# A change to a kernel

A Trainium2 kernel in raw Bass. Each change is traced through the code before it is run; then its result is given, and at the end why.

## The inputs

From the reference program:

~~~python
D_MODEL = 1024
BATCH = 1
SEQ = 256
DEPTH = 1
HEAD_DIM = 64
BLK = 128
NEG_INF = -1e30
SWA_WINDOW = 128
A_Q_HEADS = 4
A_KV_HEADS = 2
A_GROUP = A_Q_HEADS // A_KV_HEADS
A_COLS = (A_Q_HEADS + 2 * A_KV_HEADS) * HEAD_DIM
DILATED_PAIRS = ((128, 1), (512, 4), (2048, 16))
B_N_GROUPS = len(DILATED_PAIRS)
B_HEADS_PER_GROUP = 4
B_HEADS = B_N_GROUPS * B_HEADS_PER_GROUP
B_COLS = 3 * B_HEADS * HEAD_DIM
SEQ_ALIGN = BLK * max(d for _, d in DILATED_PAIRS)
C_HEADS = 8
C_NOPE = 64
C_ROPE = 32
C_V = 64
Q_LORA = 256
KV_LORA = 128
ROPE_THETA = 10000.0
C_COLS = Q_LORA + KV_LORA + C_ROPE
N_IN = A_COLS + B_COLS + C_COLS
D_MIX = A_Q_HEADS * HEAD_DIM + B_HEADS_PER_GROUP * HEAD_DIM + C_HEADS * C_V
N_BUCKETS = 32
MAX_DISTANCE = 2048
N_BIAS_HEADS = A_Q_HEADS + B_HEADS
N_GROUPS = 4
EXPERTS_PER_GROUP = 8
N_EXPERTS = N_GROUPS * EXPERTS_PER_GROUP
TOP_K = 2
D_EXPERT = 256
ROW_BLK = 256
DEEPNORM_ALPHA = (2 * DEPTH) ** 0.25
DEEPNORM_BETA = (8 * DEPTH) ** -0.25
def setup_inputs(seed=0):
    out = dict(first_inputs(seed))
    for name, value in second_inputs(seed + 1).items():
        if name != "x":
            out[name + "_2"] = value
    return out
def setup_inputs(seed=0):
    import zlib
    import numpy as np
    out = dict(_drawn_inputs(seed))
    spreads = {}
    factors = {'sinks': 7.357,
     'rel_bias': 2.99,
     'mla_q_norm': 4.641,
     'b_route_group': 4.45,
     'gqa_q_norm_2': 8.0,
     'gqa_k_norm_2': 8.0,
     'mem_norm_2': 8.0,
     'diff_lambda_2': 2.882,
     'diff_subln_2': 8.0,
     'b_route_expert': 2.982}
    for name, (base, spread) in spreads.items():
        noise = np.random.default_rng([zlib.crc32(name.encode()), seed]).standard_normal(out[name].shape)
        drawn = base * np.exp(spread * noise) if base else spread * noise
        out[name] = __import__('jax').numpy.asarray(drawn.astype(out[name].dtype))
    for name, factor in factors.items():
        out[name] = (out[name] * factor).astype(out[name].dtype)
    return out
~~~

## The kernel

This version passes the check below. Parts that the changes do not touch are left out, as marked.

~~~python
import math
from contextlib import ExitStack
import numpy as np
import concourse.bass as bass
from concourse import mybir
F32 = mybir.dt.float32
BF16 = mybir.dt.bfloat16
F32R = mybir.dt.float32r
I32 = mybir.dt.int32
ALU = mybir.AluOpType
ACT = mybir.ActivationFunctionType
X = mybir.AxisListType.X
P = 128
T = 256
D = 1024
KC = D // P
COLS = 256
SLOT = KC * COLS
RING = 12
NEG = -1.0e30
LOW = -3.0e38
HD = 64
# ... lines 23 to 29 left out
BIAS_HEADS = A_HEADS + B_HEADS * B_GROUPS
VALS = 3 * P - 1
GROUPS, PER_GROUP = 4, 8
EXPERTS = GROUPS * PER_GROUP
# ... lines 34 to 36 left out
AT_ONCE = 4
PLACES = P // AT_ONCE
BUNCHES = EXPERTS // AT_ONCE
ROUNDS = T // PLACES
ABSENT = -1024.0
# ... lines 42 to 45 left out
GATE_TILES = (9, 10, 11, 17, 18, 19, 22, 23)
# ... lines 47 to 128 left out
PIECES = {f"bunch{b}_{k}": 2 for b in range(BUNCHES) for k in range(GATE_UP)}
def slot_of(n):
    if n < FIRST_EXPERT:
        return n % MIXERS_RING
    return EXPERT_SLOTS[n - FIRST_EXPERT] if n < FIRST2 else (n - FIRST2) % MIXERS_RING
def bunch_item(b, j):
# ... lines 135 to 141 stand in the diff
    jobs = [("xt", k) for k in range(4)] + [("bias",), ("cnat", 0), ("cnat", 1), ("vec",)]
    jobs += [("tile1", n) for n in range(4)]
    jobs += [("ct",), ("tile1", 4), ("ckt",), ("avn",), ("cq", 0, 0), ("cq", 0, 1), ("cq", 1, 0), ("cq", 1, 1)]
    jobs += [("tile1", 5)] + [("ck", k) for k in range(4)] + [("cv", 0), ("cv", 1)]
    jobs += [("tile1", 10)] + [("cqt", k) for k in range(4)] + [("tile1", 11)]
    turns.append((jobs, None))
# ... lines 148 to 152 left out
    for n, s in enumerate(steps):
        turns.append((fill[n:n + 1], s))
    for h in range(B_HEADS):
# ... lines 156 to 162 stand in the diff
        turned = [[("xt2", l, tt, half) for half in range(2)] for tt in range(2)]
        if l == 0:
            jobs = [("mk", l, 0), ("mk", l, 1), ("mv", l, 0)] + turned[0] + turned[1] + [("mv", l, 1)]
        else:
            jobs = turned[0] + [("mk", l, 0)] + turned[1] + [("mk", l, 1)]
        for n in range(6):
            jobs.append(("tile2", l, n))
# ... lines 170 to 175 left out
        before, behind = ([[] for _ in range(len(steps) + 2)] for _ in range(2))
# ... lines 177 to 195 left out
JOBS = [job for jobs, _ in TURNS for job in jobs]
JOB = {job: n for n, job in enumerate(JOBS)}
BY_DVE = [job[0] in TAKEN_BY_DVE for job in JOBS]
def taken(n):
    return sum(BY_DVE[m] == BY_DVE[n] for m in range(n + 1))
# ... lines 201 to 212 left out
    for n, (kind, l, h) in enumerate(STEPS):
# ... lines 214 to 227 left out
    kind = job[0]
# ... lines 229 to 237 left out
    if kind in ("mk", "mv"):
# ... lines 239 to 250 left out
OF_TILES, OF_ITEMS = ("tile1", "tile2"), ("bv", "y1", "y2")
SPLITS = []
# ... lines 253 to 264 left out
    before = [UNIT_OWNER[u - UNITS] for u, owner in enumerate(UNIT_OWNER) if owner == split and u >= UNITS]
# ... lines 266 to 288 left out
MIX_PARTS = [[(4, 8), (0, 3), (3, 4)]] + [[(0, 7), (7, 8)]] * LAYERS
# ... lines 290 to 293 left out
def build(nc, ins, out):
    ctx = ExitStack()
    with ctx:
        def sb(name, shape, dt=F32):
            return ctx.enter_context(nc.sbuf_tensor(name, shape, dt))
        def sem(name):
            return ctx.enter_context(nc.semaphore(name))
# ... lines 301 to 317 left out
        bias = sb("bias", [P, BIAS_HEADS * T])
        probs = sb("probs", [P, 2 * 1152])
# ... lines 320 to 327 left out
        router = router_w[:, :].rearrange("p (k n) -> p k n", k=KC)
        flags = sb("flags", [P, 2 * (ROUNDS - 1) * BUNCHES + 2], I32)
        psum = ctx.enter_context(nc.psum_tensor("psum", [P, 8, 512], F32))
        def bank(n):
            return psum[:, n, :]
        def c_(name):
            a, b = CONST[name]
            return const[:, a:b]
        ident, swap, headsum, before = c_("ident"), c_("swap"), c_("headsum"), c_("before")
        slots = ring[:, :].rearrange("p (s k n) -> p s k n", s=RING, k=KC)
        x2 = x_nat[:, :].rearrange("p (t d) -> p t d", t=2)
        x4 = x_nat[:, :].rearrange("p (t k q) -> p t k q", t=2, k=KC)
        xT3 = xT[:, :].rearrange("p (k t) -> p k t", k=KC)
        y_nat = tiles[:, 0:2048].rearrange("p (t d) -> p t d", t=2)
        xT_1 = k_c[:, :].rearrange("p (k t) -> p k t", k=KC)
        mix3 = mixT[:, :].rearrange("p (k t) -> p k t", k=KC)
        a_high3, x_low3, mix_low3 = (a[:, :].rearrange("p (k t) -> p k t", k=KC) for a in (a_high, x_low, mix_low))
        def split_of(n):
            wide = P if SPLITS[n][0] in OF_TILES else COLS
# ... lines 347 to 380 left out
        places4 = tiles[:, 0:256].rearrange("p (t e s) -> p t e s", t=2, e=AT_ONCE)
        places2 = tiles[:, 0:256].rearrange("p (t s) -> p t s", t=2)
        weighed4 = tiles[:, 256:512].rearrange("p (t e s) -> p t e s", t=2, e=AT_ONCE)
# ... lines 384 to 398 left out
        x4 = x_nat[:, :].rearrange("p (t k q) -> p t k q", t=2, k=KC)
        used = [0]
        def col(n, rows_=P):
            a = used[0]
            used[0] += n
            assert used[0] <= 256
# ... lines 405 to 411 stand in the diff
        mem_sq, mem_rs = col(2), col(2)
        x_sq, x_rs = col(2), col(2)
        y_sq, y_ms, y_rs = col(8), col(2), col(2)
        lam_s, lam_e, neg_lam = col(4), col(4), col(2)
        lam_p = v_nat[:, 1024:1280]
        sub_g = col(2)
# ... lines 418 to 431 left out
        def rcol(n):
            a = rt[0]
# ... lines 434 to 440 stand in the diff
        e_mx1, e_mx2, e_t, e_x, w_1, w_2 = rcol(2), rcol(2), rcol(2), rcol(2), rcol(2), rcol(2)
        chosen, gates, rank = rcol(64), rcol(64), rcol(64)
        cnt_b, more_f, scan = rcol(BUNCHES), rcol(56), rcol(56)
        any_more = rcol(1)
        ones = rcol(P)
        rank3 = rank.rearrange("p (t e) -> p t e", t=2)
        gates3 = gates.rearrange("p (t e) -> p t e", t=2)
        chosen3 = chosen.rearrange("p (t e) -> p t e", t=2)
# ... lines 449 to 451 left out
        loaded = [sem(f"loaded{s}") for s in range(EXPERT_RING)]
        x_in, const_in, vec_in, small_in = sem("x_in"), sem("const_in"), sem("vec_in"), sem("small_in")
        const_rest_in = sem("const_rest_in")
        ln1_in, ln2_in, post_in = sem("ln1_in"), sem("ln2_in"), sem("post_in")
        table_in, bias_out, bias_in, mem_in = sem("table_in"), sem("bias_out"), sem("bias_in"), sem("mem_in")
        bias_b_in = sem("bias_b_in")
        p_ready = sem("p_ready")
        p_act, p_dve = sem("p_act"), sem("p_dve")
        setup = sem("setup")
        c_sums, c_rstd, c_scaled = sem("c_sums"), sem("c_rstd"), sem("c_scaled")
        qc_roped, kc_roped = sem("qc_roped"), sem("kc_roped")
        scores, maxed, exped = sem("scores"), sem("maxed"), sem("exped")
        normed, turned, turned_out = sem("normed"), sem("turned"), sem("turned_out")
        o_ready, o_out = sem("o_ready"), sem("o_out")
        mem_sum, mem_scaled = sem("mem_sum"), sem("mem_scaled")
        mem_turned, memT_out = sem("mem_turned"), sem("memT_out")
# ... lines 468 to 473 stand in the diff
        gu_ready, gate_exped, hidden_done = sem("gu_ready"), sem("gate_exped"), sem("hidden_done")
        hT_ready, hT_out = sem("hT_ready"), sem("hT_out")
        y_ready, y0_out, y1_out, summed = sem("y_ready"), sem("y0_out"), sem("y1_out"), sem("summed")
        more_in, more_down_in, more_used = sem("more_in"), sem("more_down_in"), sem("more_used")
        moe_done = sem("moe_done")
        x_scaled = sem("x_scaled")
        y_sum, y_rstd, x_done = sem("y_sum"), sem("y_rstd"), sem("x_done")
        lam_sum, lam_exp = sem("lam_sum"), sem("lam_exp")
        sigmoid = sem("sigmoid")
        roped, squared, gate_silu, gated = sem("roped"), sem("squared"), sem("gate_silu"), sem("gated")
        o_squared, sub_done, k_copied = sem("o_squared"), sem("sub_done"), sem("k_copied")
        router_in, latent_in = sem("router_in"), sem("latent_in")
        highs, lows = sem("highs"), sem("lows")
        x_highs, x_lows, mix_highs, mix_lows = sem("x_highs"), sem("x_lows"), sem("mix_highs"), sem("mix_lows")
        act_chain, dve_chain, moe_chain = sem("act_chain"), sem("dve_chain"), sem("moe_chain")
        stored = sem("stored")
        def rope_nth(l, n):
            order = [j[2] for j in JOBS if j[0] == "swap" and j[1] == l]
            return l * len(order) + order.index(n) + 1
        def silu_nth(l, n):
            order = [j[2] for j in JOBS if j[0] == "tile2" and j[1] == l and j[2] in GATE_TILES]
            return l * len(order) + order.index(n) + 1
        def hsq_nth(l, n):
            order = [j[2] for j in JOBS if j[0] == "hsq" and j[1] == l]
# ... lines 498 to 500 left out
        def _(sp):
# ... lines 502 to 531 left out
            def used_up(n):
                if n in LAST_SPLIT:
                    sp.wait_ge(lows, LAST_SPLIT[n] + 1)
                else:
                    sp.wait_ge(p_ready, LAST_JOB[ITEMS[n]] + 1)
# ... lines 537 to 543 left out
            def free_for_experts(n):
# ... lines 545 to 550 left out
                elif k < RING - 1:
                    owners = {UNIT_OWNER[u] for u in range(units_before(OPENING[1])) if u % UNITS // 2 == (k - 5) % 3}
                    sp.wait_ge(p_ready, max(max(users(n)) for n in owners) + 1)
# ... lines 554 to 558 left out
                    sp.wait_ge(maxed, STEP[("B", 0, B_HEADS - 1)] + 1)
                elif k == PROBS_T:
                    sp.wait_ge(o_ready, LAST_OUT_1)
# ... lines 562 to 568 stand in the diff
                free_for_experts(n)
                b, j = divmod(n - FIRST_EXPERT, PER_BUNCH)
                e = b * AT_ONCE + j % AT_ONCE
                to = expert_slot(n)
                if j < GATE_UP:
                    half = j // AT_ONCE
# ... lines 575 to 581 left out
            sp.dma_start(ident, ins["const_table"][:, 0:P]).then_inc(const_in, 16)
            sp.dma_start(x2, ins["x"][0].rearrange("(t p) d -> p t d", p=P)).then_inc(x_in, 16)
            for n in range(FIRST_EXPERT):
# ... lines 585 to 587 left out
                if n == 2:
                    sp.dma_start(const[:, P:N_CONST], ins["const_table"][:, P:N_CONST]).then_inc(const_rest_in, 16)
                    sp.wait_ge(p_dve, taken(JOB[("bias",)]))
                    sp.dma_start(bias_dram, bias_sb).then_inc(bias_out, 16)
                if n == 3:
                    sp.dma_start(w_uq, ins["w_uq"][0].rearrange("(k p) n -> p k n", p=P)).then_inc(latent_in, 16)
                    sp.dma_start(w_ukv, ins["w_ukv"][0]).then_inc(latent_in, 16)
# ... lines 595 to 601 left out
            with sp.If(some):
                with sp.Fori(0, ROUNDS - 1) as r:
                    with sp.Fori(0, BUNCHES) as g:
                        flag = sp.value_load(flags[0:1, bass.ds(r * BUNCHES + g, 1)], min_val=0, max_val=1)
                        with sp.If(flag):
                            n = sp.value_load(flags[0:1, bass.ds(r * BUNCHES + g + 56, 1)], min_val=0, max_val=55)
                            sp.wait_ge(y_ready, n * 2 + 2 * BUNCHES)
# ... lines 609 to 631 left out
        def _(pool):
            def small_loads():
                def vec(at, n, src):
                    pool.dma_start(vec_rows[at:at + n, 0:src.shape[1]], src).then_inc(vec_in, 16)
                vec(0, 16, ins["pre_norm_2"].rearrange("l (k q) -> (l k) q", q=P))
                vec(16, 16, ins["mem_norm_2"].rearrange("l (k q) -> (l k) q", q=P))
                vec(32, 2, ins["mla_q_norm"].rearrange("l (k q) -> (l k) q", q=P))
                vec(34, 1, ins["mla_kv_norm"])
                for at, name in ((35, "diff_subln_2"), (37, "gqa_q_norm_2"), (39, "gqa_k_norm_2")):
# ... lines 641 to 649 stand in the diff
            pool.dma_start(router[:, :, 0:GROUPS],
                           ins["w_route_group"][0].rearrange("(k p) n -> p k n", p=P)).then_inc(router_in, 16)
            for g in range(GROUPS):
                pool.dma_start(router[:, :, GROUPS + PER_GROUP * g:GROUPS + PER_GROUP * (g + 1)],
                               ins["w_route_expert"][0, g].rearrange("(k p) n -> p k n", p=P)).then_inc(router_in, 16)
            pool.wait_ge(bias_out, 16)
            pool.wait_ge(p_ready, JOB[("cv", 1)] + 1)
            pool.dma_start(bias3[:, A_HEADS:BIAS_HEADS, :], shifted_rows(A_HEADS, BIAS_HEADS - A_HEADS)
                           ).then_inc(bias_b_in, 16)
            for n, name in enumerate(("ln1_g", "ln1_b")):
                pool.dma_start(ln_row[:, n, :], ins[name][0].partition_broadcast(P)).then_inc(ln1_in, 16)
            pool.wait_ge(gu_half, 1)
            pool.dma_start(mem_nat, ins["mem_2"][0].rearrange("(t p) d -> p t d", p=P)).then_inc(mem_in, 16)
            pool.wait_ge(gu_ready, 1 + FIRST_SLOTS.index(LN_ROWS) // PER_BUNCH)
            for n, name in enumerate(("ln2_g", "ln2_b")):
                pool.dma_start(ln_row[:, n, :], ins[name][0].partition_broadcast(P)).then_inc(ln2_in, 16)
            pool.wait_ge(p_ready, JOB[("mv", 0, 1)] + 1)
# ... lines 667 to 670 left out
        def _(pe):
# ... lines 672 to 686 left out
            def natural_product(dst, job, low, order, waits):
# ... lines 688 to 696 left out
            def output_product(dst, job, phase):
                order = [k for a, b in MIX_PARTS[phase] for k in range(a, b)]
                waits = {a: mix_part(phase, n) for n, (a, b) in enumerate(MIX_PARTS[phase])}
                return natural_product(dst, job, mix_low3, order, waits if job[-2:] == (0, 0) else {})
            def from_act(job):
                pe.wait_ge(p_act, taken(JOB[job]))
            def from_dve(job):
                pe.wait_ge(p_dve, taken(JOB[job]))
# ... lines 705 to 710 left out
            def turn4(dst, src4, k):
                for c in range(2):
                    for tt in range(2):
                        mm = pe.transpose(dst[:, c * T + tt * P:c * T + tt * P + P], src4[:, tt, 2 * k + c, :], ident)
                return mm
            def run(job, j):
                kind = job[0]
                dst = bank(6 + j % 2)
                if j >= 2:
                    if BY_DVE[j - 2]:
                        pe.wait_ge(p_dve, taken(j - 2))
                    else:
                        pe.wait_ge(p_act, taken(j - 2))
# ... lines 724 to 734 left out
                elif kind == "bias":
                    pe.wait_ge(table_in, 48)
                    pe.wait_ge(setup, 1)
# ... lines 738 to 798 left out
                                       start=(k == 0), stop=(k == KC - 1))
                elif kind == "mv":
# ... lines 801 to 828 stand in the diff
                    for c in range(4):
                        mm = pe.matmul(dst[:, P * c:P * c + P], x4[:, tt, 4 * half + c, :],
# ... lines 831 to 851 left out
                mm.then_inc(p_ready, 1)
# ... lines 853 to 860 left out
            def run_scores(step):
# ... lines 862 to 871 left out
                elif kind == "C":
                    from_act(("cqt", 3))
                    pe.wait_ge(setup, 2)
# ... lines 875 to 995 left out
            def gather_half(half):
                dst = bank(4 + half)
                for c in range(4):
                    k = 4 * half + c
                    for tt in range(2):
                        mm = pe.matmul(dst[:, P * c:P * c + P],
                                       x2[:, tt, :].rearrange("p (q k) -> p k q", k=KC)[:, k, :],
                                       places2[:, tt, :], start=(tt == 0), stop=(tt == 1))
                mm.then_inc(gathered_ready, 1)
# ... lines 1005 to 1048 left out
            def turn_memory(k):
                pe.wait_ge(mem_scaled, 2)
                turn4(bank(4), mem4, k).then_inc(mem_turned, 1)
            def more_bunch(n):
                i = n + BUNCHES
                pe.wait_ge(placed, i + 1)
                gather()
                pe.wait_ge(gathered_out, 2 * i + 2)
                for e in range(AT_ONCE):
                    pe.wait_ge(more_in, n * (32 * AT_ONCE) + 32 * (e + 1))
# ... lines 1059 to 1070 left out
                for e in range(AT_ONCE):
                    pe.wait_ge(more_down_in, n * (16 * AT_ONCE) + 16 * (e + 1))
                    for half in range(2):
                        for k in range(2):
                            a = D * k + 512 * half
                            mm = pe.matmul(bank((7, 5)[half])[PLACES * e:PLACES * e + PLACES, :],
                                           hiddenT[:, k, PLACES * e:PLACES * e + PLACES], more_d[:, a:a + 512],
                                           start=(k == 0), stop=(k == 1))
                        if e == AT_ONCE - 1:
                            mm.then_inc(y_ready, 1)
                    if e < AT_ONCE - 1:
                        mm.then_inc(more_used, 1)
                pe.wait_ge(y0_out, i + 1)
# ... lines 1084 to 1097 stand in the diff
                        for m in range(4):
                            pe.matmul(bank(m), diagonal[:, P * (m // 2):P * (m // 2) + P],
                                      x2[:, m // 2, 512 * (m % 2):512 * (m % 2) + 512],
                                      start=True, stop=False, skip_group_check=True)
                    if b + 1 < BUNCHES:
                        if b > MEM_AT:
                            pe.wait_ge(memT_out, b - MEM_AT)
                        pe.wait_ge(placed, b + 2)
# ... lines 1106 to 1112 left out
                    pe.wait_ge(back_out, min(b + 2, BUNCHES))
                    pe.wait_ge(gathered_out, 2 * min(b + 2, BUNCHES))
# ... lines 1115 to 1163 left out
        def _(act):
            chain = [0]
            def link(ins_):
                chain[0] += 1
                ins_.then_inc(act_chain, 1)
                act.wait_ge(act_chain, chain[0])
            act.preload_act_table_set("natural_log_exp_and_others")
            act.dma_start(bucket_sb[:, 0:VALS], ins["const_bucket"]).then_inc(table_in, 16)
            act.dma_start(rel_sb, ins["rel_bias"]).then_inc(table_in, 16)
            act.dma_start(unseen_sb, ins["const_unseen"]).then_inc(table_in, 16)
            def take(job, j):
                kind = job[0]
                src = bank(6 + j % 2)
# ... lines 1177 to 1186 stand in the diff
                    n = job[1]
                    q = n < 2 or 4 <= n < 10
                    op = act.activation(tile3[:, n, :], src[:, 0:T], ACT.Copy, scale=(HD ** -0.5 if q else 1.0))
                elif kind == "avn":
                    op = act.activation(va, src[:, 0:256].rearrange("p (t n) -> p t n", t=2), ACT.Copy)
# ... lines 1192 to 1247 left out
            def gate_sigmoid(l, n):
                e = exp_tile(n)
                act.wait_ge(p_act, taken(JOB[("tile2", l, n)]))
                link(act.activation(e, e, ACT.Ln, bias=1.0))
                act.activation(e, e, ACT.Exp, scale=-1.0).then_inc(sigmoid, 1)
            def exps(step):
# ... lines 1254 to 1283 left out
                else:
                    s = bank(b0 % 3)
                    for tt in range(2):
                        op = act.activation(pr[:, T * tt:T * tt + T], s[:, T * tt:T * tt + T], ACT.Exp,
                                            bias=n_[:, tt:tt + 1], scale=HD ** -0.5, accum_out=s_[:, tt:tt + 1])
# ... lines 1289 to 1327 left out
            def x_high(phase, part):
# ... lines 1329 to 1333 left out
                act.activation(a_high3[own], (xT3 if phase else xT_1)[own], ACT.Copy).then_inc(x_highs, 1)
            def mix_high(phase, part):
                if part == 0:
                    act.wait_ge(p_ready, max(users(SPLIT[("y1", 0) if phase == 0 else ("y2", phase - 1, 0)] - 1)) + 1)
# ... lines 1338 to 1341 left out
                act.activation(a_high3[:, own, :], mix3[:, own, :], ACT.Copy).then_inc(mix_highs, 1)
# ... lines 1343 to 1363 left out
            def hidden_out(i, src):
                act.wait_ge(hT_ready, i + 1)
                act.activation(hiddenT, src[:, 0:256].rearrange("p (k s) -> p k s", k=2), ACT.Copy).then_inc(hT_out, 1)
            def y_half(i):
                act.wait_ge(y_ready, 2 * i + 1)
                act.activation(y_e[:, 0:512], bank(7), ACT.Copy).then_inc(y0_out, 1)
# ... lines 1370 to 1376 left out
            def experts():
# ... lines 1378 to 1401 left out
                act.wait_ge(y_ready, 2 * BUNCHES)
# ... lines 1403 to 1408 left out
            for jobs, what in TURNS:
# ... lines 1410 to 1416 left out
                for job in jobs:
# ... lines 1418 to 1432 left out
                    if not BY_DVE[j]:
# ... lines 1434 to 1443 left out
                        if job == ("tile2", 0, 3):
                            act.wait_ge(lam_sum, 1)
# ... lines 1446 to 1452 stand in the diff
                        act.activation(e_x, e_t, ACT.Exp).then_inc(route_x, 1)
                    if job[0] == "tile2" and job[2] in GATE_TILES:
# ... lines 1455 to 1487 left out
        def _(dve):
            chain = [0]
            def link(ins_):
                chain[0] += 1
                ins_.then_inc(dve_chain, 1)
                dve.wait_ge(dve_chain, chain[0])
# ... lines 1494 to 1504 left out
            dve.memset(zeros_b[:, :], 0.0).then_inc(setup, 1)
# ... lines 1506 to 1513 left out
            def lambda_sums():
                dve.wait_ge(small_in, 64)
# ... lines 1516 to 1521 left out
            def latent_sums():
                dve.wait_ge(p_act, taken(JOB[("cnat", 1)]))
# ... lines 1524 to 1546 left out
            def latent_rope():
                dve.wait_ge(p_act, taken(JOB[("cq", 1, 1)]))
# ... lines 1549 to 1557 left out
            def take(job, j):
                kind = job[0]
                src = bank(6 + j % 2)
                dve.wait_ge(p_ready, j + 1)
                if kind == "bias":
                    dve.wait_ge(table_in, 48)
                    dve.tensor_tensor(bias_sb, src[0:BIAS_HEADS, 0:VALS], unseen_sb, ALU.add).then_inc(p_dve, 1)
                elif kind == "y1":
                    s, tt = job[1:]
# ... lines 1567 to 1588 stand in the diff
                    cos, sin = (("cos_lin", "sin_lin") if n < 6 else ("cos_ax", "sin_ax"))
                    tl = tile3[:, n, :]
                    if n >= 12:
                        dve.wait_ge(p_act, taken(JOB[("hsq", l, n)]))
                    else:
                        dve.wait_ge(p_act, taken(JOB[("tile2", l, n)]))
# ... lines 1595 to 1598 left out
                    op.then_inc(p_dve, 1)
                    dve.wait_ge(p_dve, taken(j))
# ... lines 1601 to 1605 left out
            def exchange(l):
                dve.wait_ge(roped, rope_nth(l, 15))
                dve.wait_ge(p_act, taken(JOB[("vn", l, 16)]))
# ... lines 1609 to 1711 left out
            def scaled(n, tt):
                dve.wait_ge(ln_rstd, 2 * n + tt + 1)
                xs = x2[:, tt, :]
                dve.scalar_tensor_tensor(xs, xs, ln_rs[:, tt:tt + 1], ln_row[:, 1, :], ALU.mult, ALU.add
                                         ).then_inc(ln_done, 1)
# ... lines 1717 to 1752 stand in the diff
                link(dve.tensor_scalar(w_1, e_x, 1.0, None, ALU.add))
                link(dve.tensor_tensor(w_1, w_1, g_sum, ALU.mult))
                link(dve.reciprocal(w_1, w_1))
                link(dve.tensor_tensor(w_2, w_1, e_x, ALU.mult))
                ww = [a.unsqueeze(2).to_broadcast([P, 2, EXPERTS]) for a in (w_1, w_2)]
                one1, one2 = (a.rearrange("p (t n) -> p t n", t=2) for a in (e_one1, e_one2))
                link(dve.tensor_tensor(gates3, one1, ww[0], ALU.mult))
                link(dve.tensor_tensor(m3, one2, ww[1], ALU.mult))
                link(dve.tensor_tensor(gates, gates, e_m, ALU.add))
            def more_rounds():
                dve.wait_ge(p_dve, taken(JOB[("rank",)]))
# ... lines 1764 to 1772 left out
                while d < n:
                    link(dve.tensor_copy(b[:, 0:d], a[:, 0:d]))
                    link(dve.tensor_tensor(b[:, d:n], a[:, d:n], a[:, 0:n - d], ALU.add))
                    a, b = b, a
                    d *= 2
                link(dve.tensor_copy(flags[:, 0:n], more_f))
# ... lines 1779 to 1801 stand in the diff
            def hidden_of(i, then):
                dve.wait_ge(gate_exped, i + 1)
                then(dve.tensor_scalar(gate_e, gate_e, 1.0, None, ALU.add))
                then(dve.reciprocal(gate_e, gate_e))
                then(dve.tensor_tensor(gate_e, gate_e, bank(6)[:, 0:DE], ALU.mult))
# ... lines 1807 to 1810 left out
            def more_bunch(n, g, r):
# ... lines 1812 to 1817 left out
                places(g, r, mlink)
                dve.wait_ge(summed, i)
                back_copy(i, backs[0])
# ... lines 1821 to 1827 stand in the diff
                for b in range(BUNCHES):
                    hidden_of(b, link)
                    if b + 1 < BUNCHES:
                        back_copy(b + 1, backs[(b + 1) % 2])
                    if b + 2 < BUNCHES:
                        places(b + 2, None, link)
# ... lines 1834 to 1880 left out
            def sub_norm(l, n):
                dve.wait_ge(p_act, taken(JOB[("hso", l, n)]))
# ... lines 1883 to 1891 left out
            def gained(l, m, tt):
                if (m, tt) == (0, 0):
                    dve.wait_ge(post_in, 32)
                dve.wait_ge(p_act, taken(JOB[("y2", l, m, tt)]))
                own = slice(COLS * m, COLS * m + COLS)
                return dve.tensor_tensor(y_nat[:, tt, own], y_nat[:, tt, own], post_row[:, l, own], ALU.mult)
            def end_layer(l, tt):
                dve.wait_ge(p_act, taken(JOB[("y2", l, 3, tt)]))
                dve.tensor_reduce(y_ms[:, tt:tt + 1], y_sq[:, 4 * tt:4 * tt + 4], X, ALU.add).then_inc(y_sum, 1)
                link(gained(l, 3, tt))
                dve.wait_ge(y_rstd, 2 * l + tt + 1)
                dve.scalar_tensor_tensor(x2[:, tt, :], y_nat[:, tt, :], y_rs[:, tt:tt + 1], x2[:, tt, :],
                                         ALU.mult, ALU.add).then_inc(x_done, 1)
# ... lines 1905 to 1907 left out
            for jobs, what in TURNS:
# ... lines 1909 to 1932 left out
                for job in jobs:
                    if job == ("cnat", 0):
# ... lines 1935 to 1937 left out
                        dve.tensor_copy(causal_b[:, :], c_("causal")).then_inc(setup, 1)
# ... lines 1939 to 1944 left out
                        latent_sums()
                    if job == ("tile1", 2):
# ... lines 1947 to 1952 stand in the diff
                        for part in (2 * job[2], 2 * job[2] + 1):
                            x_low_part(job[1] + 1, part)
                    if job == ("cq", 1, 1):
                        latent_rope()
                    if job[:2] == ("y1", 3):
                        dve.wait_ge(p_dve, taken(j))
# ... lines 1959 to 1966 stand in the diff
                        dve.wait_ge(lam_exp, 1)
                        le = lam_e.rearrange("p (l a) -> p l a", l=2)
                        link(dve.tensor_tensor(neg_lam, le[:, :, 1], le[:, :, 0], ALU.subtract))
                        for l in range(LAYERS):
                            dve.tensor_scalar(neg_lam[:, l:l + 1], neg_lam[:, l:l + 1], -LAMBDA_INIT[l], None, ALU.add)
# ... lines 1972 to 2024 left out
~~~

## The check

Each version is built for the chip and then run in the instruction-level simulator with its race detector on. The run must end, and the outputs must be finite and agree with the reference within bounds. A version can fail by a data race, a semaphore race, a deadlock, NaN or inf, wrong values, a read of memory that it has not written, or a refusal by the build. The simulator fills memory that was never written with NaN and refuses most reads of bytes that still belong to an earlier tile.

## Change 1, to the kernel above

~~~diff
--- before.py
+++ after.py
@@ -135,7 +135,7 @@
     return FIRST_EXPERT + PER_BUNCH * b + j
 def all_loaded(n):
     return 16 * sum(PIECES.get(ITEMS[m], 1) for m in range(n + 1) if slot_of(m) == slot_of(n))
-TAKEN_BY_DVE = ("bias", "xt2", "y1", "logit", "logitT", "rank", "swap")
+TAKEN_BY_DVE = ("bias", "xt2", "y1", "logit", "rank", "swap")
 Y_ORDER = ((0, 0), (0, 1), (1, 0), (1, 1), (2, 0), (3, 0), (2, 1), (3, 1))
 def schedule():
     turns = []
@@ -156,7 +156,9 @@
         turns.append((fill[12 + h:13 + h], ("B", 0, h)))
     turns += [([], None), ([], None)]
     jobs = [("y1", s, tt) for s, tt in Y_ORDER]
-    jobs += [("x1t", k) for k in range(4)] + [("logit",), ("logitT",), ("rank",)]
+    for tt in range(2):
+        jobs += [("x1t", tt, 0), ("x1t", tt, 1), ("logit", tt)]
+    jobs += [("rank",)]
     turns.append((jobs, None))
     turns.append(([], "experts"))
     for l in range(LAYERS):
@@ -405,7 +407,7 @@
             return small[0:rows_, a:a + n]
         eps6, eps5 = col(1), col(1)
         sink = col(A_HEADS)
-        route_b = col(1)
+        route_row = col(GROUPS + EXPERTS)
         c_sq, c_rs = col(4), col(4)
         mx, nm, sm, sink_e = col(2 * 8), col(2 * 4), col(2 * 4), col(2 * 2)
         ln_stats, ln_mv, ln_rs = col(2 * 12), col(4), col(2)
@@ -434,7 +436,6 @@
             rt[0] += n
             assert rt[0] <= 2048
             return probs[:, a:a + n]
-        logitT_sb = rcol(T)
         lg = rcol(72).rearrange("p (t n) -> p t n", t=2)
         g_mx, g_sc, g_one, g_dif, g_exp, g_sum = rcol(2), rcol(8), rcol(8), rcol(8), rcol(8), rcol(2)
         e_m, e_sc, e_one1, e_one2 = rcol(64), rcol(64), rcol(64), rcol(64)
@@ -468,6 +469,7 @@
         ln_var, ln_rstd, ln_done = sem("ln_var"), sem("ln_rstd"), sem("ln_done")
         route_dif, route_exp, route_m, route_x = sem("route_dif"), sem("route_exp"), sem("route_m"), sem("route_x")
         chosen_done, routed = sem("chosen_done"), sem("routed")
+        ranked, located = sem("ranked"), sem("located")
         placed, gathered_ready, gathered_out = sem("placed"), sem("gathered_ready"), sem("gathered_out")
         back_ready, back_out = sem("back_ready"), sem("back_out")
         gu_half = sem("gu_half")
@@ -562,7 +564,7 @@
                 elif k == LN_ROWS:
                     sp.wait_ge(ln_done, 2)
                 elif k == X_T:
-                    sp.wait_ge(p_ready, JOB[("logit",)] + 1)
+                    sp.wait_ge(p_ready, JOB[("logit", 1)] + 1)
                 else:
                     sp.wait_ge(p_ready, JOB[("y1", 3, 1)] + 1)
             def load_expert(n):
@@ -641,9 +643,11 @@
                     for j in range(2):
                         pool.dma_start(vec_rows[at:at + 2, HD * j:HD * j + HD], ins[name]).then_inc(vec_in, 16)
                 pool.dma_start(sink, ins["sinks"][0].partition_broadcast(P)).then_inc(small_in, 16)
-                pool.dma_start(route_b[0:GROUPS, :], ins["b_route_group"].rearrange("o g -> g o")).then_inc(small_in, 16)
-                pool.dma_start(route_b[GROUPS:GROUPS + EXPERTS, :],
-                               ins["b_route_expert"].rearrange("o g e -> (g e) o")).then_inc(small_in, 16)
+                pool.dma_start(route_row[:, 0:GROUPS], ins["b_route_group"][0].partition_broadcast(P)
+                               ).then_inc(small_in, 16)
+                pool.dma_start(route_row[:, GROUPS:GROUPS + EXPERTS],
+                               ins["b_route_expert"].rearrange("o g e -> (o g e)").partition_broadcast(P)
+                               ).then_inc(small_in, 16)
                 pool.dma_start(lam_p, ins["diff_lambda_2"].rearrange("l a d -> (l a d)").partition_broadcast(P)
                                ).then_inc(small_in, 16)
             small_loads()
@@ -801,28 +805,26 @@
                     l, tt = job[1:]
                     mm = natural(dst[:, 0:256], memT[l], tt, slot(f"mem_v{l}"), 0, 256)
                 elif kind == "x1t":
-                    pe.wait_ge(ln_done, 2)
-                    mm = turn4(dst, x4, job[1])
+                    tt, half = job[1:]
+                    pe.wait_ge(ln_done, tt + 1)
+                    for c in range(4):
+                        mm = pe.transpose(dst[:, P * c:P * c + P], x4[:, tt, 4 * half + c, :], ident)
                 elif kind == "logit":
-                    from_act(("x1t", 3))
+                    tt = job[1]
                     pe.wait_ge(router_in, 16 * (1 + GROUPS))
                     for k in range(KC):
-                        mm = pe.matmul(dst[0:GROUPS + EXPERTS, 0:T], router[:, k, :], xT3[:, k, :],
+                        if k % 4 == 0:
+                            from_act(("x1t", tt, k // 4))
+                        mm = pe.matmul(dst[:, 0:GROUPS + EXPERTS], xT3[:, k, P * tt:P * tt + P], router[:, k, :],
                                        start=(k == 0), stop=(k == KC - 1))
-                elif kind == "logitT":
-                    from_dve(("logit",))
-                    n = GROUPS + EXPERTS
-                    for tt in range(2):
-                        mm = pe.transpose(dst[:, n * tt:n * tt + n], logitT_sb[0:n, P * tt:P * tt + P],
-                                          ident[0:n, 0:n])
                 elif kind == "rank":
                     pe.wait_ge(chosen_done, 1)
                     e = EXPERTS
                     pe.matmul(dst[:, 0:e], before, chosen3[:, 0, :], start=True, stop=True)
                     pe.matmul(dst[:, e:2 * e], before, chosen3[:, 1, :], start=True, stop=False)
-                    pe.matmul(dst[:, e:2 * e], ones, chosen3[:, 0, :], start=False, stop=True)
-                    pe.matmul(dst[:, 2 * e:3 * e], ones, chosen3[:, 0, :], start=True, stop=False)
-                    mm = pe.matmul(dst[:, 2 * e:3 * e], ones, chosen3[:, 1, :], start=False, stop=True)
+                    pe.matmul(dst[:, e:2 * e], ones, chosen3[:, 0, :], start=False, stop=True).then_inc(ranked, 1)
+                    for tt in range(2):
+                        mm = pe.matmul(bank(3)[:, 0:e], ones, chosen3[:, tt, :], start=(tt == 0), stop=(tt == 1))
                 elif kind == "xt2":
                     l, tt, half = job[1:]
                     pe.wait_ge(x_scaled, 2 * l + tt + 1)
@@ -1084,14 +1086,15 @@
                 pe.wait_ge(y1_out, i + 1)
                 add_back(backs[0])
             def experts():
+                pe.wait_ge(setup, 2)
+                pe.wait_ge(located, 1)
+                gather_half(0)
                 pe.wait_ge(p_dve, taken(JOB[("rank",)]))
-                pe.wait_ge(setup, 2)
-                pe.wait_ge(placed, 1)
-                gather_half(0)
                 for b in range(BUNCHES):
                     gate_up(b, 0)
                     if b == 0:
                         gather_half(1)
+                        pe.wait_ge(placed, 1)
                         turn_weighed()
                     gate_up(b, 1)
                     if b == 0:
@@ -1177,10 +1180,13 @@
                 act.wait_ge(p_ready, j + 1)
                 if kind == "vec":
                     op = act.activation(vecs[:, :], src[:, 0:41], ACT.Copy)
-                elif kind in ("xt", "x1t"):
+                elif kind == "xt":
                     k = job[1]
-                    to = xT_1 if kind == "xt" else xT3
-                    op = act.activation(to[:, 2 * k:2 * k + 2, :], src.rearrange("p (c t) -> p c t", c=2), ACT.Copy)
+                    op = act.activation(xT_1[:, 2 * k:2 * k + 2, :], src.rearrange("p (c t) -> p c t", c=2), ACT.Copy)
+                elif kind == "x1t":
+                    tt, half = job[1:]
+                    op = act.activation(xT3[:, 4 * half:4 * half + 4, P * tt:P * tt + P],
+                                        src.rearrange("p (c t) -> p c t", c=4), ACT.Copy)
                 elif kind == "cnat":
                     op = act.activation(c_nat[:, job[1], :], src[:, 0:C_COLS], ACT.Copy)
                 elif kind == "tile1":
@@ -1446,7 +1452,7 @@
                             act.activation(lam_e, lam_s, ACT.Exp).then_inc(lam_exp, 1)
                     elif job[:2] == ("y1", 3):
                         layer_stats(0, job[2])
-                    elif job[0] == "logitT":
+                    elif job == ("logit", 1):
                         act.wait_ge(route_dif, 1)
                         act.activation(g_exp, g_dif, ACT.Exp).then_inc(route_exp, 1)
                         act.wait_ge(route_m, 1)
@@ -1567,22 +1573,16 @@
                     xs = x2[:, tt, 256 * s:256 * s + 256]
                     dve.scalar_tensor_tensor(xs, xs, ALPHA, src[:, 0:256], ALU.mult, ALU.add).then_inc(p_dve, 1)
                 elif kind == "logit":
-                    n = GROUPS + EXPERTS
-                    dve.tensor_scalar(logitT_sb[0:n, :], src[0:n, 0:T], route_b[0:n, :], None, ALU.add
+                    dve.wait_ge(small_in, 64)
+                    dve.tensor_tensor(lg[:, job[1], :], src[:, 0:GROUPS + EXPERTS], route_row, ALU.add
                                       ).then_inc(p_dve, 1)
-                elif kind == "logitT":
-                    dve.tensor_copy(lg, src[:, 0:72].rearrange("p (t n) -> p t n", t=2)).then_inc(p_dve, 1)
                 elif kind == "xt2":
                     l, tt, half = job[1:]
                     g = vecs[:, 8 * l + 4 * half:8 * l + 4 * half + 4].unsqueeze(2).to_broadcast([P, 4, P])
                     dve.tensor_tensor(xT3[:, 4 * half:4 * half + 4, P * tt:P * tt + P],
                                       src.rearrange("p (c t) -> p c t", c=4), g, ALU.mult).then_inc(p_dve, 1)
                 elif kind == "rank":
-                    e = EXPERTS
-                    link(dve.tensor_tensor(rank, src[:, 0:2 * e], chosen, ALU.mult))
-                    link(dve.tensor_scalar(e_sc, chosen, -ABSENT, ABSENT, ALU.mult, ALU.add))
-                    link(dve.tensor_tensor(rank, rank, e_sc, ALU.add))
-                    dve.tensor_reduce(cnt_b, src[:, 2 * e:3 * e].rearrange("p (b e) -> p b e", b=BUNCHES), X, ALU.max
+                    dve.tensor_reduce(cnt_b, bank(3)[:, 0:EXPERTS].rearrange("p (b e) -> p b e", b=BUNCHES), X, ALU.max
                                       ).then_inc(p_dve, 1)
                 elif kind == "swap":
                     l, n = job[1:]
@@ -1717,36 +1717,45 @@
             def first_of(one, score, best, values3, n):
                 def wide(a):
                     return a.unsqueeze(2).to_broadcast([P, 2, n])
-                order = c_("first32")[:, EXPERTS - n:EXPERTS].unsqueeze(1).to_broadcast([P, 2, n])
+                order = c_("first32")[:, EXPERTS - n:EXPERTS]
                 one3, score3 = (a.rearrange("p (t n) -> p t n", t=2) for a in (one, score))
                 link(dve.tensor_reduce(best, values3, X, ALU.max))
-                link(dve.tensor_tensor(score3, values3, wide(best), ALU.is_equal))
-                link(dve.tensor_tensor(score3, score3, order, ALU.mult))
+                for tt in range(2):
+                    op = dve.scalar_tensor_tensor(score3[:, tt], values3[:, tt], best[:, tt:tt + 1], order,
+                                                  ALU.is_equal, ALU.mult)
+                link(op)
                 link(dve.tensor_reduce(e_t, score3, X, ALU.max))
                 link(dve.tensor_tensor(one3, score3, wide(e_t), ALU.is_equal))
-            def route():
-                dve.memset(ones, 1.0)
-                dve.wait_ge(p_dve, taken(JOB[("logitT",)]))
+            def choose():
+                dve.wait_ge(p_dve, taken(JOB[("logit", 1)]))
                 g3, e3 = lg[:, :, 0:GROUPS], lg[:, :, GROUPS:GROUPS + EXPERTS]
                 first_of(g_one, g_sc, g_mx, g3, GROUPS)
+                link(dve.tensor_scalar(g_sc, g_one, -NEG, NEG, ALU.mult, ALU.add))
+                m4 = e_m.rearrange("p (t g e) -> p t g e", t=2, g=GROUPS)
+                shut = g_sc.rearrange("p (t g) -> p t g", t=2)
+                for tt in range(2):
+                    op = dve.tensor_tensor(m4[:, tt], e3[:, tt, :].rearrange("p (g e) -> p g e", g=GROUPS),
+                                           shut[:, tt, :].unsqueeze(2).to_broadcast([P, GROUPS, PER_GROUP]), ALU.add)
                 gw = g_mx.unsqueeze(2).to_broadcast([P, 2, GROUPS])
                 dve.tensor_tensor(g_dif.rearrange("p (t n) -> p t n", t=2), g3, gw, ALU.subtract
                                   ).then_inc(route_dif, 1)
-                m4 = e_m.rearrange("p (t g e) -> p t g e", t=2, g=GROUPS)
-                s4 = e_sc.rearrange("p (t g e) -> p t g e", t=2, g=GROUPS)
-                one = g_one.rearrange("p (t g) -> p t g", t=2)
-                for tt in range(2):
-                    ow = one[:, tt, :].unsqueeze(2).to_broadcast([P, GROUPS, PER_GROUP])
-                    ev = e3[:, tt, :].rearrange("p (g e) -> p g e", g=GROUPS)
-                    dve.tensor_tensor(m4[:, tt], ev, ow, ALU.mult)
-                    link(dve.tensor_scalar(s4[:, tt], ow, -NEG, NEG, ALU.mult, ALU.add))
-                link(dve.tensor_tensor(e_m, e_m, e_sc, ALU.add))
+                link(op)
                 m3 = e_m.rearrange("p (t n) -> p t n", t=2)
                 first_of(e_one1, e_sc, e_mx1, m3, EXPERTS)
                 link(dve.scalar_tensor_tensor(e_m, e_one1, 3.0 * NEG, e_m, ALU.mult, ALU.add))
                 first_of(e_one2, e_sc, e_mx2, m3, EXPERTS)
                 dve.tensor_tensor(chosen, e_one1, e_one2, ALU.add).then_inc(chosen_done, 1)
                 dve.tensor_tensor(e_t, e_mx2, e_mx1, ALU.subtract).then_inc(route_m, 1)
+                dve.wait_ge(chosen_done, 1)
+                link(dve.tensor_scalar(e_sc, chosen, -ABSENT, ABSENT, ALU.mult, ALU.add))
+            def locate_first(src):
+                dve.wait_ge(ranked, 1)
+                link(dve.tensor_tensor(rank, src[:, 0:2 * EXPERTS], e_sc, ALU.add))
+                for tt in range(2):
+                    op = located_in(0, None, tt)
+                op.then_inc(located, 1)
+            def gates_of():
+                m3 = e_m.rearrange("p (t n) -> p t n", t=2)
                 dve.wait_ge(route_exp, 1)
                 link(dve.tensor_reduce(g_sum, g_exp.rearrange("p (t n) -> p t n", t=2), X, ALU.add))
                 dve.wait_ge(route_x, 1)
@@ -1779,23 +1788,28 @@
                 link(dve.tensor_copy(flags[:, n:2 * n], a))
                 dve.tensor_copy(flags[:, 2 * n:2 * n + 1], any_more).then_inc(routed, 1)
             LINKS = 4
-            def places(g, r, then):
+            def located_in(g, r, tt):
                 if isinstance(g, int):
-                    rk, gt = (a[:, :, AT_ONCE * g:AT_ONCE * g + AT_ONCE] for a in (rank3, gates3))
+                    rk = rank3[:, tt, AT_ONCE * g:AT_ONCE * g + AT_ONCE]
                     pl = c_("places")[:, 0:PLACES]
                 else:
-                    rk, gt = (a[:, :, bass.ds(g * AT_ONCE, AT_ONCE)] for a in (rank3, gates3))
+                    rk = rank3[:, tt, bass.ds(g * AT_ONCE, AT_ONCE)]
                     at = CONST["places"][0] + PLACES
                     pl = const[:, bass.ds(r * PLACES + at, PLACES)]
-                pw = pl.unsqueeze(1).to_broadcast([P, AT_ONCE, PLACES])
+                return dve.tensor_tensor(places4[:, tt], rk.unsqueeze(2).to_broadcast([P, AT_ONCE, PLACES]),
+                                         pl.unsqueeze(1).to_broadcast([P, AT_ONCE, PLACES]), ALU.is_equal)
+            def weigh(g):
                 for tt in range(2):
-                    rw = rk[:, tt, :].unsqueeze(2).to_broadcast([P, AT_ONCE, PLACES])
-                    op = dve.tensor_tensor(places4[:, tt], rw, pw, ALU.is_equal)
+                    gt = (gates3[:, tt, AT_ONCE * g:AT_ONCE * g + AT_ONCE] if isinstance(g, int)
+                          else gates3[:, tt, bass.ds(g * AT_ONCE, AT_ONCE)])
+                    op = dve.tensor_tensor(weighed4[:, tt], places4[:, tt],
+                                           gt.unsqueeze(2).to_broadcast([P, AT_ONCE, PLACES]), ALU.mult)
+                op.then_inc(placed, 1)
+            def places(g, r, then):
+                for tt in range(2):
+                    op = located_in(g, r, tt)
                 then(op)
-                for tt in range(2):
-                    gw = gt[:, tt, :].unsqueeze(2).to_broadcast([P, AT_ONCE, PLACES])
-                    op = dve.tensor_tensor(weighed4[:, tt], places4[:, tt], gw, ALU.mult)
-                op.then_inc(placed, 1)
+                weigh(g)
             def back_copy(i, to):
                 dve.wait_ge(back_ready, i + 1)
                 dve.tensor_copy(to, bank(7)[:, 0:256]).then_inc(back_out, 1)
@@ -1821,7 +1835,9 @@
                 hidden_of(i, mlink)
                 y_half(i)
             def experts():
-                places(0, None, link)
+                gates_of()
+                dve.wait_ge(located, 1)
+                weigh(0)
                 back_copy(0, backs[0])
                 places(1, None, link)
                 more_rounds()
@@ -1947,6 +1963,8 @@
                         latent_norm()
                     if job == ("ct",):
                         lambda_sums()
+                    if job == ("rank",):
+                        locate_first(bank(6 + j % 2))
                     if BY_DVE[j]:
                         take(job, j)
                     if job[0] == "xt2" and job[3] == 1:
@@ -1959,8 +1977,10 @@
                         moments(job[2], x_half)
                         centred(0, job[2], ln1_in, x_half)
                         scaled(0, job[2])
-                    if job == ("logitT",):
-                        route()
+                    if job == ("x1t", 0, 0):
+                        dve.memset(ones, 1.0)
+                    if job == ("logit", 1):
+                        choose()
                     if job[0] == "tile2" and job[2] in GATE_TILES:
                         gates_due.append(job[1:])
                     if job == ("tile2", 0, 3):
~~~

### Trace

1. The hunks in order.
 - TAKEN_BY_DVE loses "logitT". The job list becomes x1t(0,0), x1t(0,1), logit 0, x1t(1,0), x1t(1,1), logit 1, rank.
 - `route_b = col(1)` becomes `route_row = col(36)`. `logitT_sb` (256 columns of `probs`) goes. Semaphores `ranked` and `located` are new.
 - SP's X_T wait names ("logit", 1). Pool broadcasts the route biases over rows.
 - PE: x1t per half tile, logits in natural layout, token counts in bank 3, `ranked` on the third rank matmul.
 - PE experts: `gather_half(0)` waits for `located`; the waits for the rank job and `placed` move later.
 - ACT: x1t copies one tile's four chunks into xT3; the routing exps hang on ("logit", 1).
 - DVE: logit adds the bias row; rank's job only reduces counts; `first_of` is fused; `route` splits into `choose`, `locate_first` and `gates_of`; `places` splits into `located_in` and `weigh`; the `ones` memset moves to x1t(0,0).

2. Column space. The printed cols add to 2+4+36+8+36+30+4+4+12+10+2 = 148 of 256, guarded by `assert used[0] <= 256`. Lines 418 to 431 are left out and may take more, so the total cannot be formed; 108 columns remain for them. `probs` shrinks by 256 columns against `rt[0] <= 2048`.

3. Bias row. Sink, group row, expert row and lambda each add 16, so `small_in` ends at 64 as before. The logit job waits `small_in, 64`, so all 36 columns on 128 partitions are written before the read. [4] and [32] broadcast to the widths of their destinations.

4. x1t. Tile 0 waits `ln_done >= 1`. Is that enough? `Y_ORDER` finishes (3,0) before (3,1), and `scaled(0, tt)` follows each, so the first increment belongs to tile 0. While PE transposes tile 0, DVE may still write x2[:, 1, :], which is other bytes. Four 128-column transposes fill one bank of 512 fp32. ACT's view "p (c t)" with c=4 gives [P,4,128], matching xT3[:, 4*half:4*half+4, P*tt:P*tt+P]. Is xT3 overwritten early? The x1t jobs stand after every y1 job on PE's queue, and ACT waits `p_ready, j + 1`, so the y1 matmuls have finished by then.

5. Logits. Each of 8 matmuls has stationary [128,128] and moving [128,36], with output [128,36]. At k=0 and k=4 PE waits for that tile's half copies. Bank turns: logit 0 waits x1t(0,0) from ACT, x1t(1,1) waits logit 0 from DVE, rank waits x1t(1,1). `taken` counts by engine. DVE's add takes one PSUM input and one SBUF input, legal by the Trainium skill's PSUM page. SP frees X_T after logit 1, the last reader of xT3.

6. `choose`. It waits `p_dve` through logit 1, which covers both rows of `lg`. The fused op has a [P,1] scalar `best`, linked beforehand, and 2-D operands of n columns; its result is the order value where equal, else 0, as before. The mask is now e + 0 or e - 1e30, and the open group keeps its exact values. The second pass adds -3e30 at the first choice; eight open experts remain competitive, so both choices agree with the old ones and everything stays finite.

7. `link(op)` after the g_dif instruction. Does the chain count slip? `op` is the second m4 add; the increment is attached to that object, and the later g_dif increments only `route_dif`. The chain rises by one and the wait follows. VectorE's queue is strict FIFO by the Trainium skill, and the tile 0 add precedes `op`. e_m is complete before `first_of` reads it.

8. Rank values. `e_sc` becomes 0 for chosen and -1024 otherwise, linked after `chosen_done`; PE only reads `chosen`. PSUM rank plus that is the true rank for chosen tokens and below -700 for others, which matches no place. The old product with `chosen` is thus not needed.

9. Rank banks. Could DVE read the rank bank while PE writes it? `ranked` is attached to the third matmul; the skill says matmuls complete in program order, so all 64 columns are in. PE's next two matmuls go to bank 3, another bank. Their group opens with start=True and accumulates [128,32]. DVE reads bank 3 in `take` after `p_ready, j + 1`. Earlier users of bank 3 are attention work, whose output precedes y1; PE reaches rank only through DVE's `chosen_done` and ACT's x1t copies, both behind that work on their queues.

10. Expert start. `gather_half(0)` writes bank 4 before the wait for the rank job. Is that a clash with DVE? DVE then holds only bank 3 and the rank bank, 6 or 7. Before any `gate_up` PE waits `p_dve` through rank, so banks 3, 6 and 7 are released. `located` comes from the second is_equal, in order after the first, so places2 is fully written; rank was linked before it.

11. `weigh(0)`. DVE finishes `gates_of`, whose last op is linked, waits `located`, multiplies and raises `placed` to 1. PE waits `placed, 1` before `turn_weighed`. Does places(1) overwrite places2 under `gather_half(1)`? DVE's `back_copy(0, ...)` waits `back_ready >= 1`; that gather precedes `turn_weighed` on PE, which closes it. The next `placed` is 2, met by PE's wait b + 2 at b=0; counts for later bunches are unchanged.

12. Cycles. `choose` no longer waits for ACT; ACT waits `route_dif` and `route_m`, both raised in `choose`. PE rank waits `chosen_done`; `locate_first` waits `ranked`; `gates_of` waits for ACT's exps. `gate_up(0, 0)`, which stands before the `placed` wait, has no printed need of the weights. No cycle is formed.

13. The `ones` memset moves earlier. DVE has then waited for y1(3,1) on PE, so attention's reads of `probs` are over. PE reads `ones` only after `chosen_done`, later on the same DVE queue. `x_half` is defined in left-out lines; its last printed DVE use comes before the memset.

14. Dynamic rounds: rank3[:, tt, ds] is [P,4], broadcast to [P,4,32] as before; `places` keeps its link between match and weight.

15. Weighing up: the riskiest new access is DVE reading the rank bank while PE still works; it is closed by `ranked` together with the move of the counts to bank 3 and the later `pe.wait_ge(p_dve, taken(JOB[("rank",)]))`. Left-out column allocations remain unseen. The forecast is a pass.

Verdict before the run: it passes the check (chance of passing: 84 in 100).

### Result

The version passed the check. It also gave the right result on a Trainium2 chip.

## Why change 1 passed

A near version failed with a data race:

~~~text
RaceCondition: Single-core race (core 0)
READ(probs) without proper synchronization with prior op WRITE(probs) which is DVE instruction #258, but this READ is only synchronized with DVE instructions through #257.
Prior Instruction I-7097 : DVE TensorScalarPtr wait:S[chosen_done]>=1 out=[dt.float32@probs_set+172:[[2304, 128], [1, 64]]] in=[dt.float32@probs_set+376:[[2304, 128], [1, 64]], 1024, -1024] op0=AluOpType.mult reverse0=False op1=AluOpType.add reverse1=False apply_transpose=False is_tensor_scalar_addr=False is_scalar_tensor_tensor=False is_tensor_tensor_scan=False negate_second_output=False 
[cut]
~~~

From that version to this one:

~~~diff
--- before.py
+++ after.py
@@ -1746,7 +1746,7 @@
                 first_of(e_one2, e_sc, e_mx2, m3, EXPERTS)
                 dve.tensor_tensor(chosen, e_one1, e_one2, ALU.add).then_inc(chosen_done, 1)
+                dve.tensor_tensor(e_t, e_mx2, e_mx1, ALU.subtract).then_inc(route_m, 1)
                 dve.wait_ge(chosen_done, 1)
-                dve.tensor_scalar(e_sc, chosen, -ABSENT, ABSENT, ALU.mult, ALU.add)
-                dve.tensor_tensor(e_t, e_mx2, e_mx1, ALU.subtract).then_inc(route_m, 1)
+                link(dve.tensor_scalar(e_sc, chosen, -ABSENT, ABSENT, ALU.mult, ALU.add))
             def locate_first(src):
                 dve.wait_ge(ranked, 1)
~~~

The easiest place to break is `e_sc`. `choose` fills it and `locate_first` adds it to the rank counts, both on DVE. What keeps it right is `link(dve.tensor_scalar(e_sc, chosen, -ABSENT, ABSENT, ALU.mult, ALU.add))`: `link` puts an increment on `dve_chain` and makes DVE wait for it before going on.

The near version had the bare `dve.tensor_scalar(e_sc, ...)`. Its message names that write: I-7097, 64 columns at `probs` offset 172, fed from offset 376. Counting the printed `rcol` calls puts `e_sc` at 172 and `chosen` at 376. The printed part of the message does not name the reader; in the printed code only the add in `locate_first` reads `e_sc` after that write. The only wait printed there is `ranked`. That leads through PE back to `chosen_done`, which was raised before the `e_sc` write, so it covers DVE only through #257 and not #258.

The message thus applies this rule: issue order on DVE does not order a read after a write. The Trainium skill's VectorE page likewise measures such stale reads, but also says one intervening DVE op removed them. The near version had the `e_t` subtract between, so harm on a chip is not shown.

The trace in hindsight. Step 8 decided it, by noting that `e_sc` is "linked after `chosen_done`"; it did not ask what else would order the read in `locate_first`. Step 15 ranked the rank bank as riskiest, while the near run broke at `e_sc`. Step 6 miscounts in passing: eight open experts compete for the first choice, but seven are left for the second once the first is masked; its conclusion stands. The 148 columns and `small_in` at 64 recount correctly. Left-out lines carried step 9's earlier users of bank 3, step 11's raise of `back_ready`, and step 12's view of `gate_up`. The result settles the column space left open in step 2, since the build accepted it.

To carry over. When a DVE routine is split around work on another engine, check that each intermediate written in the first part and read in the second is covered by a completion wait or an explicit drain. A semaphore returning from the other engine covers only the DVE instructions up to the increment it answered.
